# A change to a kernel

A Trainium2 kernel in Tile. Each change is traced through the code before it is run; then its result is given, and at the end why.

## The reference

~~~python
import numpy as np
def setup_inputs():
    B, S, N, D = (16, 4096, 2048, 512)
    return {'x': np.random.randn(B, S, D).astype(np.float32), 'indices': np.sort(np.stack([np.random.choice(S, N, replace=False) for _ in range(B)]), axis=1).astype(np.int64), 'w': np.random.randn(D, D).astype(np.float32)}
def reference(x, indices, w):
    B, S, D = x.shape
    N = indices.shape[1]
    b_idx = np.arange(B)[:, None]
    gathered = x[b_idx, indices, :].copy()
    cs = np.cumsum(gathered, axis=1)
    return np.matmul(cs, w).astype(np.float32)
import numpy as _np_drawn
_drawn = setup_inputs
def setup_inputs():
    _np_drawn.random.seed(137565180)
    return _drawn()
~~~

## The kernel

This version passes the check below.

~~~python
from contextlib import ExitStack
import concourse.bass as bass
import concourse.tile as tile
from concourse import bass_utils, mybir
from concourse._compat import with_exitstack
P = 128
FP32 = mybir.dt.float32
FP16 = mybir.dt.float16
U32 = mybir.dt.uint32
class Lane:
    def __init__(self, eng):
        self.eng = eng
        self.seen = {}
    def need(self, sem, value, base=None):
        seen = self.seen if base is None else self.in_pass
        if base is None and value <= 0 or sem.num in seen and seen[sem.num] >= value:
            return
        self.eng.wait_ge(sem, value if base is None else base + value if value else base)
        seen[sem.num] = value
    def new_pass(self):
        self.in_pass = {}
@with_exitstack
def kernel_body(
    ctx: ExitStack,
    tc: tile.TileContext,
    x: bass.AP,
    indices: bass.AP,
    w: bass.AP,
    out: bass.AP,
):
    nc = tc.nc
    B, S, D = x.shape
    N = indices.shape[1]
    R = 2
    Q = P // R
    DC = D // P
    NT = N // P
    T = B * NT
    G = T // R
    GB = NT // R
    KI = T // P
    FIRST = 2 * R
    NG = 16
    LEAD = 3
    FAR = 6
    NH = 8
    NA = 4
    NB = 4
    NC = 4
    W = 2
    H = 1
    NO = 4
    U = NT
    V = max(U, W * R * NO)
    assert V % U == 0 and V % (W * R * NO) == 0 and T % V == 0 and U % NG == 0 and U % NA == 0 and U % (R * NC) == 0 and U % NB == 0
    assert D == 512 and N % (R * P) == 0 and T % P == 0
    x_flat = x.rearrange("b s d -> (b s) d")
    const = ctx.enter_context(tc.tile_pool(name="const", bufs=1))
    ps = ctx.enter_context(tc.tile_pool(name="ps", bufs=1, space=bass.MemoryType.PSUM))
    idx_first = const.tile([P, FIRST, 2], U32)
    idx64 = const.tile([P, KI, 2 * P], U32)
    idxf = const.tile([P, KI, P], FP32)
    idxg = const.tile([P, KI, P], U32)
    w32 = const.tile([P, DC, D], FP32)
    w16 = const.tile([P, DC, D], FP16)
    ut = const.tile([P, R, Q], FP16)
    uq = const.tile([P, P], FP16)
    ident = const.tile([P, P], FP32)
    zeros = const.tile([P, D], FP16)
    spare = const.tile([P, 1], FP16)
    g32 = [const.tile([P, R, D], FP32, name=f"g32_{i}") for i in range(NG // R)]
    g16 = [const.tile([P, R, D], FP16, name=f"g16_{i}") for i in range(NH)]
    cst = [const.tile([P, DC, R, P], FP16, name=f"cst{i}") for i in range(NC)]
    ob = [const.tile([P, W, R, D], FP32, name=f"ob{i}") for i in range(NO)]
    pa = [ps.tile([P, DC, R, Q], FP32, name=f"pa{i}") for i in range(NA)]
    pb = [ps.tile([P, D], FP32, name=f"pb{i}") for i in range(NB)]
    ctx.enter_context(tc.tile_critical(no_gpsimd_drain=True))
    def sem(name):
        return tc.alloc_semaphore(name)
    s_z, s_ut, s_wc, s_if, s_pt, s_prep, s_of, s_c = (
        sem(f"s_{n}") for n in ("z", "ut", "wc", "if", "pt", "prep", "of", "c")
    )
    s_first = [sem(f"s_first{k}") for k in range(2)]
    s_w = [sem(f"s_w{c}") for c in range(DC)]
    s_idx = [sem(f"s_idx{k}") for k in range(KI)]
    s_ol = sem("s_ol")
    s_g = [sem(f"s_g{i}") for i in range(NG)]
    s_o = [sem(f"s_o{i}") for i in range(NO)]
    s_a = sem("s_a")
    s_d = sem("s_d")
    s_b = sem("s_b")
    s_e = sem("s_e")
    pool, pe, dve, act, sp = (
        Lane(e) for e in (nc.gpsimd, nc.tensor, nc.vector, nc.scalar, nc.sync)
    )
    casts = []
    cast_by = []
    for u in range(T):
        far = min(FAR, 2 if u < R else 3 + (u + 4) // 8, 3 + (T - 1 - u) // 6)
        casts.append([])
        while len(cast_by) <= min(u + far, T - 1):
            n = R if far > 5 and len(cast_by) % R == 0 else 1
            casts[u].append((len(cast_by), n))
            cast_by += [cast_by[-1] + 1 if cast_by else 1] * n
    for u in range(2 * U + U, T - 2 * U):
        assert casts[u] == [(t + U, n) for t, n in casts[u - U]]
    def gather(t):
        g, r = divmod(t, R)
        if t >= NG:
            pool.need(s_c, cast_by[R * (g + 1) - NG - 1])
        if t < FIRST:
            pool.need(s_first[g], 16)
            ap = idx_first[:, t, 0:1]
        else:
            pool.need(s_prep, t // P + 1)
            ap = idxg[:, t // P, t % P : t % P + 1]
        nc.gpsimd.indirect_dma_start(
            out=g32[g % (NG // R)][:, r, :],
            out_offset=None,
            in_=x_flat,
            in_offset=bass.IndirectOffsetOnAxis(ap=ap, axis=0),
            element_offset=(t // NT) * S * D,
        ).then_inc(s_g[t % NG], 16)
    PLAIN = (0, 1, G - 2, G - 1)
    def cast(t, n, first=None):
        g, r = divmod(t, R)
        for u in range(t, t + n):
            act.need(s_g[u % NG], 16 * (u // NG + 1), first)
        nc.scalar.copy(
            out=g16[g % NH][:, r : r + n], in_=g32[g % (NG // R)][:, r : r + n]
        ).then_inc(s_c, 1)
    def sums(t, u, first=None):
        g, r = divmod(t, R)
        tiles = None if first is None else R * first
        pe.need(s_c, cast_by[t] if first is None else cast_by[2 * U + t] - 2 * U // R, first)
        pe.need(s_d, t - NA + 1, tiles)
        for c in range(DC):
            if c == 1 and u is not None:
                pe.need(s_e, u - NB + 1, tiles)
            mm = nc.tensor.matmul(
                out=pa[t % NA][:, c],
                lhsT=g16[g % NH][:, r, c * P : (c + 1) * P],
                rhs=uq[:] if first is None and g in PLAIN else ut[:],
                start=(c == 0),
                stop=(c == DC - 1),
            )
        mm.then_inc(s_a, 1)
    def carry(t, first=None):
        g, r = divmod(t, R)
        dve.need(s_a, t + 1, first)
        src = pa[t % NA][:]
        if first is None and g in PLAIN:
            dst = cst[g % NC][:, :, r, :]
            src = src.rearrange("p c r q -> p c (r q)")
        else:
            dst = cst[g % NC][:, :, :, r * Q : (r + 1) * Q]
        if t % NT == 0:
            nc.vector.tensor_copy(out=dst, in_=src).then_inc(s_d, 1)
            return
        if r == 0:
            last = cst[(g - 1) % NC][:, :, R - 1, P - 1 : P]
        elif first is None and g in PLAIN:
            last = cst[g % NC][:, :, r - 1, P - 1 : P]
        else:
            last = cst[g % NC][:, :, R - 1, r * Q - 1 : r * Q]
        dve.need(s_d, t, first)
        if first is None and g in PLAIN:
            last = last.broadcast_to([P, DC, P])
        else:
            last = last.unsqueeze(2).broadcast_to([P, DC, R, Q])
        nc.vector.tensor_tensor(out=dst, in0=src, in1=last, op=mybir.AluOpType.add).then_inc(
            s_d, 1
        )
    def project(u, t, first=None):
        g, j = divmod(u, R)
        tiles = None if first is None else R * first
        pe.need(s_e, u - NB + 1, tiles)
        pe.need(s_d, u + 1 if first is None and g in PLAIN else R * (g + 1), tiles)
        for c in range(DC):
            if c == 2 and t is not None:
                pe.need(s_d, t - NA + 1, tiles)
            mm = nc.tensor.matmul(
                out=pb[u % NB][:],
                lhsT=cst[g % NC][:, c, j, :],
                rhs=w16[:, c, :],
                start=(c == 0),
                stop=(c == DC - 1),
            )
        mm.then_inc(s_b, 1)
    def drain(u, first=None):
        g, j = divmod(u, R)
        act.need(s_b, u + 1, first)
        nc.scalar.copy(out=ob[g // W % NO][:, g % W, j], in_=pb[u % NB][:]).then_inc(s_e, 1)
    def store(g, n):
        b, h = divmod(g, GB)
        rows = out[b, h * R * P : (h + n) * R * P, :]
        src = ob[g // W % NO]
        if g in (0, G - 1):
            for j in range(R):
                sp.need(s_e, R * g + j + 1)
                nc.sync.dma_start(
                    out=rows[j * P : (j + 1) * P, :], in_=src[:, g % W, j]
                ).then_inc(s_ol if g else (s_o[0], s_of)[j >= H], 16)
            return
        sp.need(s_e, R * (g + n))
        order = "(g j p) d -> p g j d" if g in PLAIN else "(g p j) d -> p g j d"
        rows = rows.rearrange(order, p=P, j=R)
        src = src[:, g % W : g % W + n]
        if n < W:
            done = s_ol if g >= W else (s_o[0], s_of)[R + g > H]
            nc.sync.dma_start(out=rows, in_=src).then_inc(done, 16)
            return
        for i in range(H):
            part = slice(i * P // H, (i + 1) * P // H)
            nc.sync.dma_start(out=rows[part], in_=src[part]).then_inc(s_o[g // W % NO], 16)
    with nc.allow_non_contiguous_dma(reason="a few indices, one per partition"):
        for k, eng in enumerate((nc.sync, nc.scalar)):
            t = k * R
            eng.dma_start(
                out=idx_first[:, t : t + R, :],
                in_=indices[0, t * P : (t + R) * P]
                .bitcast(U32)
                .rearrange("(t p w) -> p t w", p=P, w=2),
            ).then_inc(s_first[k], 16)
    idx_rows = indices.bitcast(U32).rearrange("b (t q) -> (b t) q", q=2 * P)
    for k in range(KI):
        nc.sync.dma_start(
            out=idx64[:, k, :], in_=idx_rows[k * P : (k + 1) * P, :]
        ).then_inc(s_idx[k], 16)
    for c in range(DC):
        eng = (nc.sync, nc.scalar)[c % 2]
        eng.dma_start(out=w32[:, c, :], in_=w[c * P : (c + 1) * P, :]).then_inc(s_w[c], 16)
    for g in range(W):
        store(g, 1)
    for g in range(W, G - W, W):
        store(g, W)
    for g in range(G - W, G):
        store(g, 1)
    for i in range(G // W - NO, G // W - 1):
        sp.need(s_o[i % NO], 16 * H * (i // NO + 1))
    sp.need(s_ol, 16 * (R + W - 1))
    nc.gpsimd.memset(ident[:], 1.0).then_inc(s_ut, 1)
    nc.gpsimd.memset(ut[:], 1.0).then_inc(s_ut, 1)
    pool.need(s_ut, 2)
    nc.gpsimd.affine_select(
        out=ident[:],
        in_=ident[:],
        compare_op=mybir.AluOpType.is_equal,
        fill=0.0,
        base=0,
        pattern=[[-1, P]],
        channel_multiplier=1,
    ).then_inc(s_ut, 1)
    nc.gpsimd.affine_select(
        out=ut[:],
        in_=ut[:],
        compare_op=mybir.AluOpType.is_ge,
        fill=0.0,
        base=0,
        pattern=[[1, R], [R, Q]],
        channel_multiplier=-1,
    ).then_inc(s_ut, 1)
    nc.gpsimd.memset(uq[:], 1.0).then_inc(s_ut, 1)
    pool.need(s_ut, 5)
    nc.gpsimd.affine_select(
        out=uq[:],
        in_=uq[:],
        compare_op=mybir.AluOpType.is_ge,
        fill=0.0,
        base=0,
        pattern=[[1, P]],
        channel_multiplier=-1,
    ).then_inc(s_ut, 1)
    for t in range(T):
        gather(t)
    nc.gpsimd.drain()
    def busy(n):
        pe.need(s_z, 1)
        for _ in range(n):
            nc.tensor.matmul(
                out=pb[NB - 1][:], lhsT=zeros[:, :P], rhs=zeros[:], start=True, stop=True
            )
    nc.vector.memset(zeros[:], 0.0).then_inc(s_z, 1)
    for k in range(KI):
        dve.need(s_idx[k], 16)
        nc.vector.tensor_copy(out=idxf[:, k, :], in_=idx64[:, k, 0::2]).then_inc(s_if, 1)
    busy(9)
    for k in range(KI):
        pe.need(s_ut, 3)
        pe.need(s_if, k + 1)
        nc.tensor.transpose(
            out=pb[k % NB][:, :P], in_=idxf[:, k, :], identity=ident[:]
        ).then_inc(s_pt, 1)
    busy(7)
    for k in range(KI):
        dve.need(s_pt, k + 1)
        nc.vector.tensor_copy(out=idxg[:, k, :], in_=pb[k % NB][:, :P]).then_inc(s_prep, 1)
    for c in range(DC // 2, DC):
        dve.need(s_w[c], 16)
        nc.vector.tensor_copy(out=w16[:, c, :], in_=w32[:, c, :]).then_inc(s_wc, 1)
    for t in range(U):
        carry(t)
    with nc.vector.Fori(U, T - U, U) as first:
        dve.new_pass()
        for t in range(U):
            carry(t, first)
    for t in range(T - U, T):
        carry(t)
    pe.need(s_ut, 6)
    pe.need(s_prep, KI)
    order = []
    done = 0
    for u in range(T):
        lead = 1 if min(u, T - 1 - u) < R * R else min(LEAD, 2 + (u + 4) // 16, 2 + (T - 1 - u) // 15)
        first = u if u // R in PLAIN else u // R * R + R - 1
        while done < T and done <= max(first, u + lead):
            order.append((True, done))
            done += 1
        order.append((False, u))
    head = order.index((False, 2 * U - 1)) + 1
    tail = order.index((False, T - 2 * U - 1)) + 1
    step = 2 * U
    for i in range(head + step, tail):
        assert order[i] == (order[i - step][0], order[i - step][1] + U)
    def run(i, first=None):
        is_sums, t = order[i]
        after = next((v for k, v in order[i + 1 :] if k != is_sums), None)
        if first is not None:
            t -= 2 * U
            after -= 2 * U
        if is_sums:
            sums(t, after, first)
        else:
            pe.need(s_wc, DC)
            project(t, after, first)
    for i in range(head):
        run(i)
    with nc.tensor.Fori(2 * U // R, (T - 2 * U) // R, U // R) as first:
        pe.new_pass()
        for i in range(head, head + step):
            run(i, first)
    for i in range(tail, len(order)):
        run(i)
    act.need(s_z, 1)
    nc.scalar.copy(out=spare[:], in_=zeros[:, :1])
    for c in range(DC // 2):
        act.need(s_w[c], 16)
        nc.scalar.copy(out=w16[:, c, :], in_=w32[:, c, :]).then_inc(s_wc, 1)
    def step(u, first=None):
        if first is None and u == min(W * R * NO, 2 * U - 1):
            act.need(s_of, 16 * (R + W - 1 - H))
        if u % (W * R) == 0:
            stored = first if first is None else first * (16 * H) // (R * W * NO)
            act.need(s_o[u // R // W % NO], 16 * H * (u // R // W // NO), stored)
        for t, n in casts[u if first is None else 2 * U + u]:
            cast(t if first is None else t - 2 * U, n, first)
        drain(u, first)
    for u in range(2 * U):
        step(u)
    with nc.scalar.Fori(2 * U, T - 2 * U, V) as first:
        act.new_pass()
        for u in range(V):
            step(u, first)
    for u in range(T - 2 * U, T):
        step(u)
_INS = ['x', 'indices', 'w']
_OUTS = [((16, 2048, 512), 'float32')]
def kernel(**inputs):
    import numpy as _np
    import concourse.bacc as _bacc
    import concourse.tile as _tile
    from concourse import mybir as _mybir
    from concourse.bass_utils import run_bass_kernel_spmd as _run
    nc = _bacc.Bacc("TRN2", target_bir_lowering=False, num_devices=1)
    arrays, args = {}, []
    for name in _INS:
        a = _np.ascontiguousarray(inputs[name])
        if a.dtype.kind in "iu":
            a = a.astype(_np.int64)
        arrays[f"in_{name}_dram"] = a
        args.append(nc.dram_tensor(f"in_{name}_dram", a.shape, _mybir.dt.from_np(a.dtype), kind="ExternalInput").ap())
    for i, (shape, dtype) in enumerate(_OUTS):
        dt = _mybir.dt.from_np(_np.dtype(dtype))
        args.append(nc.dram_tensor(f"out_{i}_dram", shape, dt, kind="ExternalOutput").ap())
    with _tile.TileContext(nc) as tc:
        kernel_body(tc, *args)
    r = _run(nc, [arrays], core_ids=[0])
    got = tuple(r.results[0][f"out_{i}_dram"] for i in range(len(_OUTS)))
    return got[0]
~~~

## The check

Each version is built for the chip and then run in the instruction-level simulator with its race detector on. The run must end, and the outputs must be finite and agree with the reference within bounds. A version can fail by a data race, a semaphore race, a deadlock, NaN or inf, wrong values, a read of memory that it has not written, or a refusal by the build. The simulator fills memory that was never written with NaN and refuses most reads of bytes that still belong to an earlier tile. Tile gives a tile its slot at its first write; tiles of one tag take their slots in the order in which the code first writes them, while other ready work may be reordered; a deadlock over slots is found when the kernel is built.

## Change 1, to the kernel above

~~~diff
--- before.py
+++ after.py
@@ -41,18 +41,17 @@
     KI = T // P
     FIRST = 2 * R
     NG = 16
-    LEAD = 3
-    FAR = 6
+    LEAD = 2
+    FAR = 4
     NH = 8
     NA = 4
     NB = 4
     NC = 4
     W = 2
-    H = 1
     NO = 4
     U = NT
     V = max(U, W * R * NO)
-    assert V % U == 0 and V % (W * R * NO) == 0 and T % V == 0 and U % NG == 0 and U % NA == 0 and U % (R * NC) == 0 and U % NB == 0
+    assert U == NT == NG == W * R * NO and V % U == 0 and V % (W * R * NO) == 0 and T % V == 0 and U % NG == 0 and U % NA == 0 and U % (R * NC) == 0 and U % NB == 0
     assert D == 512 and N % (R * P) == 0 and T % P == 0
     x_flat = x.rearrange("b s d -> (b s) d")
     const = ctx.enter_context(tc.tile_pool(name="const", bufs=1))
@@ -77,12 +76,13 @@
     ctx.enter_context(tc.tile_critical(no_gpsimd_drain=True))
     def sem(name):
         return tc.alloc_semaphore(name)
-    s_z, s_ut, s_wc, s_if, s_pt, s_prep, s_of, s_c = (
-        sem(f"s_{n}") for n in ("z", "ut", "wc", "if", "pt", "prep", "of", "c")
+    s_z, s_ut, s_wc, s_if, s_pt, s_prep, s_c = (
+        sem(f"s_{n}") for n in ("z", "ut", "wc", "if", "pt", "prep", "c")
     )
     s_first = [sem(f"s_first{k}") for k in range(2)]
     s_w = [sem(f"s_w{c}") for c in range(DC)]
     s_idx = [sem(f"s_idx{k}") for k in range(KI)]
+    s_f = [sem(f"s_f{i}") for i in range(NO)]
     s_ol = sem("s_ol")
     s_g = [sem(f"s_g{i}") for i in range(NG)]
     s_o = [sem(f"s_o{i}") for i in range(NO)]
@@ -194,25 +194,21 @@
     def store(g, n):
         b, h = divmod(g, GB)
         rows = out[b, h * R * P : (h + n) * R * P, :]
-        src = ob[g // W % NO]
+        i = g // W % NO
+        src = ob[i]
+        done = s_ol if g >= G - 2 * W else s_f[i] if 0 < g < W * NO and g % W else s_o[i]
         if g in (0, G - 1):
             for j in range(R):
                 sp.need(s_e, R * g + j + 1)
                 nc.sync.dma_start(
                     out=rows[j * P : (j + 1) * P, :], in_=src[:, g % W, j]
-                ).then_inc(s_ol if g else (s_o[0], s_of)[j >= H], 16)
+                ).then_inc(s_f[0] if j and not g else done, 16)
             return
         sp.need(s_e, R * (g + n))
         order = "(g j p) d -> p g j d" if g in PLAIN else "(g p j) d -> p g j d"
-        rows = rows.rearrange(order, p=P, j=R)
-        src = src[:, g % W : g % W + n]
-        if n < W:
-            done = s_ol if g >= W else (s_o[0], s_of)[R + g > H]
-            nc.sync.dma_start(out=rows, in_=src).then_inc(done, 16)
-            return
-        for i in range(H):
-            part = slice(i * P // H, (i + 1) * P // H)
-            nc.sync.dma_start(out=rows[part], in_=src[part]).then_inc(s_o[g // W % NO], 16)
+        nc.sync.dma_start(
+            out=rows.rearrange(order, p=P, j=R), in_=src[:, g % W : g % W + n]
+        ).then_inc(done, 16)
     with nc.allow_non_contiguous_dma(reason="a few indices, one per partition"):
         for k, eng in enumerate((nc.sync, nc.scalar)):
             t = k * R
@@ -230,15 +226,15 @@
     for c in range(DC):
         eng = (nc.sync, nc.scalar)[c % 2]
         eng.dma_start(out=w32[:, c, :], in_=w[c * P : (c + 1) * P, :]).then_inc(s_w[c], 16)
-    for g in range(W):
+    for g in range(W * NO):
         store(g, 1)
-    for g in range(W, G - W, W):
+    for g in range(W * NO, G - 2 * W, W):
         store(g, W)
-    for g in range(G - W, G):
+    for g in range(G - 2 * W, G):
         store(g, 1)
-    for i in range(G // W - NO, G // W - 1):
-        sp.need(s_o[i % NO], 16 * H * (i // NO + 1))
-    sp.need(s_ol, 16 * (R + W - 1))
+    for i in range(G // W - NO, G // W - 2):
+        sp.need(s_o[i % NO], 16 * (i // NO + 1))
+    sp.need(s_ol, 16 * (R + 2 * W - 1))
     nc.gpsimd.memset(ident[:], 1.0).then_inc(s_ut, 1)
     nc.gpsimd.memset(ut[:], 1.0).then_inc(s_ut, 1)
     pool.need(s_ut, 2)
@@ -347,11 +343,11 @@
         act.need(s_w[c], 16)
         nc.scalar.copy(out=w16[:, c, :], in_=w32[:, c, :]).then_inc(s_wc, 1)
     def step(u, first=None):
-        if first is None and u == min(W * R * NO, 2 * U - 1):
-            act.need(s_of, 16 * (R + W - 1 - H))
         if u % (W * R) == 0:
-            stored = first if first is None else first * (16 * H) // (R * W * NO)
-            act.need(s_o[u // R // W % NO], 16 * H * (u // R // W // NO), stored)
+            i, slot = divmod(u // (W * R), NO)
+            if first is None and i == 1:
+                act.need(s_f[slot], 16 * (W - 1 + (slot == 0) * (R - 1)))
+            act.need(s_o[slot], 16 * i, first)
         for t, n in casts[u if first is None else 2 * U + u]:
             cast(t if first is None else t - 2 * U, n, first)
         drain(u, first)
~~~

### Trace

1. Hunks in order.
- Constants: LEAD 3 to 2, FAR 6 to 4, H removed, assert extended. They feed `casts`, `cast_by` and `order`.
- Semaphores: `s_of` goes and `s_f[0..3]` arrives.
- `store`: a new choice among `s_ol`, `s_f[i]` and `s_o[i]`; the split over H goes.
- Store loops: groups 0..7 and 124..127 are stored singly, the others in pairs; the final SP waits change.
- `step`: ACT waits on `s_f` and `s_o` before reusing `ob`.

2. Build asserts. NT = 2048/128 = 16, so U = 16. NG = 16 and W*R*NO = 2*2*4 = 16. V = 16, T = 256, G = 128. The new equality holds. No use of H or `s_of` is left: `store`, the final waits and `step` have all been rewritten.

3. Store semaphores, first generation. Group 0: `done` is `s_o[0]` since 0 < g fails. Its j=0 DMA adds 16 to `s_o[0]` and its j=1 DMA adds 16 to `s_f[0]`. Group 1 adds 16 to `s_f[0]`, giving 32. Groups 2, 4 and 6 add 16 to `s_o[1..3]`; groups 3, 5 and 7 add 16 to `s_f[1..3]`. ACT at u = 16, 20, 24, 28 has i = 1 and waits on `s_f[slot]` for 16*(1 + (slot==0)*1), which is 32, 16, 16, 16. It also waits on `s_o[slot]` for 16. Each wait is the full sum of its semaphore, so no partial count of two DMAs can satisfy it.

4. Middle and end of `s_o`. Pair 4 (g=8) brings `s_o[0]` to 32. In the ACT loop `first` = 32, 48, ..., 208, with i = 0, so `base` alone is the wait: 32 at u=32, where 16*i is 16*2. At tile 48 it is 48. The multiplier is 16 per 16 tiles, which fits. In the tail, u=224 gives i=14 and 224, and u=248 gives i=15 and 240 on slot 2; slot 2 had pairs 2, 6, ..., 58, which is 15 increments. The final SP waits are `s_o[0]` and `s_o[1]` at 256, from 16 pairs each. `s_ol` gets g = 124, 125, 126 once and 127 twice, 80 in all, against 16*(2+4-1) = 80. Stores 58 and 59 are covered by ACT's waits at u=248 and 252. This side closes.

5. Cast schedule with FAR = 4. The line is `n = R if far > 5 and len(cast_by) % R == 0 else 1`. `far` is at most 4, so n is always 1. Then `cast_by += [cast_by[-1] + 1 ...] * n` gives `cast_by[t] = t + 1`. Before the change, steady state had n = 2, one increment per group. Now `s_c` rises once per tile, 16 per U tiles. The periodic assert holds: `casts[u] == [(u+4, 1)]` for u from 32 to 223. The build does not stop here.

6. Who waits on `s_c`? `gather` runs unrolled: `pool.need(s_c, cast_by[R*(g+1) - NG - 1])`. For t=16, g=8, index 1, value 2: casts 0 and 1 are done. That is right for any table.

7. The other reader is `sums`: `pe.need(s_c, cast_by[t] if first is None else cast_by[2 * U + t] - 2 * U // R, first)`. In the PE loop, `first` comes from `Fori(2*U//R, (T-2*U)//R, U//R)`: 16, 24, ..., 104, stepping by 8. The wait is `first` + cast_by[32+t] - 16.
Take t = 3.
- Trip 1, first = 16, real tile 35: cast_by[35] = 36, wait 16 + 20 = 36. Correct.
- Trip 2, first = 24, real tile 51: wait 44. The needed value is cast_by[51] = 52, so it is 8 short.
- Last trip, first = 104, real tile 211: wait 124 against 212, so 88 short.
The base advances by one per group while the counter now advances by one per tile.

8. Does another wait supply the order ACT cast(t) before PE sums(t)? With LEAD = 2, `order` places sums(u+2) right before project(u), so sums(t) follows project(t-3). That project waited for `s_e` >= t-6, which is drain(t-7). ACT issues cast(u+4) before drain(u), so this covers casts through t-3. Inside sums(t), the `c == 1` wait is `s_e` >= (t-2)-3 = t-5, covering casts through t-2, and it comes after the c=0 matmul has read the tile. The wait on `s_d` for t-3 follows from earlier sums, not from cast(t). Hence tile 51's read of `g16[25 % 8 = 1][:, 1]` is unordered with cast(51)'s write there. `in_pass` only drops repeated waits and adds none.

9. Is the gap reachable in time? cast(51) must wait for its gather through `s_g`, while PE only needs old casts and drains. PE can therefore read the old contents, those of tile 35. The result would be finite and wrong, but the access is already an unordered read and write of SBUF. The Trainium skill's architecture overview says engines run in parallel and are ordered only by semaphores.

10. Remaining places. Reverse direction on `g16`: cast(t) comes after drain(t-5), whose `s_b` wait follows sums(t-16), so reuse is safe. `pa`: sums(t) waits for `s_d` t-3, scaled by R*first. `cst`: carry(t) follows sums(t), issued after project(t-3), and the slot's old tiles are at most t-7. Matmuls complete in program order per the TensorE page, so this holds. Steady project(u) for even u needs carry(u+1), and sums(u+2) is already issued, so no cycle forms. A too-small wait cannot hang either.

11. Weighing. The `ob` bookkeeping holds. The fault is the loop wait on `s_c`, which assumes one increment per pair while FAR = 4 makes every cast single. From the second PE trip on, nothing orders the cast of a tile before the matmul that reads it. The race detector should meet that before any comparison of values; wrong values rank second. The forecast is a data race on `g16` between ACT and PE.

Verdict before the run: it fails with a data race (chance of passing: 4 in 100).

### Result

The version failed with a data race.

~~~text
RaceCondition: Single-core race (core 0)
READ(g16_1_81) without proper synchronization with prior op WRITE(g16_1_81) which is Activation instruction #103, but this READ is only synchronized with Activation instructions through #101.
Prior Instruction I-2545 : ACT TensorCopy wait:S[s_g2]>=R[Activation_tmp_2530] out=[dt.float16@g16_1_81_set:[[1024, 128], [1, 512]]] in=[dt.float32@g32_1_73_set:[[1024, 128], [1, 512]]]  update:S[s_c]++1
Current Instruction I-1737 :  PE Matmult wait:S[s_d]>=R[PE_tmp_1734] out=[dt.float32@pa2_98_set:[[512, 128], [1, 128]]] in=[dt.float16@ut_67_set:[[128, 128], [1, 128]], dt.float16@g16_1_81_set:[[1024, 128], [1, 128]]] start_tensor_calc=True stop_tensor_calc=False tile_size=(128, 128) tile_position=(0, 0) 
~~~

## Trying a fix

Step 7 found this fault. PE I-1737 reads g16_1_81 before ACT I-2545, which waits on s_g2, is synchronized: #103 against #101. With pa2, this is likely tile 50, where the wait is 43 and 51 is needed. The s_c base must advance per tile.

~~~diff
--- before.py
+++ after.py
@@ -133,5 +133,5 @@
         g, r = divmod(t, R)
         tiles = None if first is None else R * first
-        pe.need(s_c, cast_by[t] if first is None else cast_by[2 * U + t] - 2 * U // R, first)
+        pe.need(s_c, cast_by[t] if first is None else cast_by[2 * U + t] - 2 * U, tiles)
         pe.need(s_d, t - NA + 1, tiles)
         for c in range(DC):
~~~

In the loop the wait becomes R*first + t + 1, the exact count after the cast being read: 51 for tile 50 and 212 for tile 211. The stronger wait could close a cycle, but cast(t) needs only drain(t-5) and its gather, both ahead of sums(t). The unrolled gather waits already use the table. The s_f, s_o and s_ol totals also close, so only a hidden second fault remains as a risk. Chance of passing: 94 in 100.

The patched version passed the check.

The run confirms that a base rising by one per tile clears the race and that the `ob` bookkeeping passes with it; the patched version was not run on a chip. The patch cures the fault with no surplus order and gives up none of the change. "needs only drain(t-5) and its gather" is false: `step` also waits on `s_o` every fourth tile. The paired branch `n = R if far > 5` remains; `tiles` would not fit its count.

## Why change 1 failed

A looped wait of the form base plus offset stays the exact count only if its base grows by what the producer posts per trip; a count that falls short is safe only where something else gives the order, such as another wait or an explicit drain. The rule comes from `need`, which adds the value to the loop variable. Before the change, `FAR = 6` made the loop's casts paired: `s_c` rose by 8 per trip of 16 tiles, as `first` does.

A chip could be harmed: the Trainium skill's architecture overview says the engines run in parallel and synchronize only through semaphores, so PE may read tile 34's sums input in place of tile 50's (not run).

The trace in hindsight. The forecast of the first run was right. Step 7 decided it, with base and counter growing at different rates; step 8 showed that no other wait fills the gap.

Step 9 is false in "PE only needs old casts and drains": sums(50) also waits for `s_d` at 47, though that does not imply cast(50).

Steps 7 to 9 follow tile 51; the reported pair is one tile earlier, sums(50). Step 8 left out the still correct wait for 50 in sums(49), which explains "through #101". The first run stopped too early to test all of the `ob` bookkeeping of steps 3 and 4, but the patched version leaves those lines unchanged and passed.

To carry over. When a constant changes how many increments a producer posts per loop period, recompute each looped wait for the second trip: to stay exact, its base must grow by the producer's increments per trip. A slower base needs something else that gives the order, such as another wait or an explicit drain, and a faster one asks for more than the read needs and may hang. The first trip proves nothing here, since the offset is computed to fit it.
